# A change to a kernel

A Trainium2 kernel in Tile. Each change is traced through the code before it is run; then its result is given, and at the end why.

## The inputs

From the reference program:

~~~python
D_MODEL = 1024
BATCH = 1
SEQ = 256
DEPTH = 2
N_A_LAYERS = DEPTH // 2
N_B_LAYERS = DEPTH - N_A_LAYERS
N_DENSE_LAYERS = (DEPTH + 1) // 2
N_MOE_LAYERS = DEPTH // 2
SB_HEADS = 16
SB_HEAD_DIM = D_MODEL // SB_HEADS
DIFF_HEADS = 8
DIFF_HEAD_DIM = D_MODEL // (2 * DIFF_HEADS)
DIFF_V_DIM = 2 * DIFF_HEAD_DIM
LAMBDA_INIT_STD = 0.1
ROPE_THETA = 500000.0
ROPE_DIM = DIFF_HEAD_DIM // 4
D_FF_DENSE = 2816
N_EXPERTS = 8
TOP_K = 2
D_FF_EXPERT = 3584
BLOCK = 128
RMS_EPS = 1e-5
kernel_name = "yoco_stickbreaking_diffattn_moe_trunk"
_drawn_inputs = setup_inputs
def setup_inputs(seed: int = 0) -> dict:
    key = jax.random.key(seed)
    ks = jax.random.split(key, 24)
    f32 = jnp.float32
    D = D_MODEL
    def w(k, shape, fan_in):
        return jax.random.normal(k, shape, f32) * (fan_in ** -0.5)
    def gain(k, shape):
        return 1.0 + 0.02 * jax.random.normal(k, shape, f32)
    kv_width = 2 * DIFF_HEADS * DIFF_HEAD_DIM + DIFF_HEADS * DIFF_V_DIM
    return {
        "x": jax.random.normal(ks[0], (BATCH, SEQ, D), f32),
        "sb_norm_g": gain(ks[1], (N_A_LAYERS, D)),
        "sb_w_qkv": w(ks[2], (N_A_LAYERS, D, 3 * SB_HEADS * SB_HEAD_DIM), D),
        "sb_w_o": w(ks[3], (N_A_LAYERS, SB_HEADS * SB_HEAD_DIM, D), SB_HEADS * SB_HEAD_DIM),
        "kv_norm_g": gain(ks[4], (D,)),
        "diff_w_kv": w(ks[5], (D, kv_width), D),
        "diff_norm_g": gain(ks[6], (N_B_LAYERS, D)),
        "diff_w_q": w(ks[7], (N_B_LAYERS, D, 2 * DIFF_HEADS * DIFF_HEAD_DIM), D),
        "diff_lambda_q1": LAMBDA_INIT_STD * jax.random.normal(ks[8], (N_B_LAYERS, DIFF_HEAD_DIM), f32),
        "diff_lambda_k1": LAMBDA_INIT_STD * jax.random.normal(ks[9], (N_B_LAYERS, DIFF_HEAD_DIM), f32),
        "diff_lambda_q2": LAMBDA_INIT_STD * jax.random.normal(ks[10], (N_B_LAYERS, DIFF_HEAD_DIM), f32),
        "diff_lambda_k2": LAMBDA_INIT_STD * jax.random.normal(ks[11], (N_B_LAYERS, DIFF_HEAD_DIM), f32),
        "diff_subln_g": gain(ks[12], (N_B_LAYERS, DIFF_V_DIM)),
        "diff_w_o": w(ks[13], (N_B_LAYERS, DIFF_HEADS * DIFF_V_DIM, D), DIFF_HEADS * DIFF_V_DIM),
        "ffn_norm_g": gain(ks[14], (DEPTH, D)),
        "dense_w_gate_up": w(ks[15], (N_DENSE_LAYERS, D, 2 * D_FF_DENSE), D),
        "dense_w_down": w(ks[16], (N_DENSE_LAYERS, D_FF_DENSE, D), D_FF_DENSE),
        "moe_w_router": w(ks[17], (N_MOE_LAYERS, D, N_EXPERTS), D),
        "moe_w_gate_up": w(ks[18], (N_MOE_LAYERS, N_EXPERTS, D, 2 * D_FF_EXPERT), D),
        "moe_w_down": w(ks[19], (N_MOE_LAYERS, N_EXPERTS, D_FF_EXPERT, D), D_FF_EXPERT),
        "final_norm_g": gain(ks[20], (D,)),
    }
def setup_inputs(seed=0):
    import zlib
    import numpy as np
    out = dict(_drawn_inputs(seed))
    spreads = {}
    factors = {'diff_norm_g': 2.787,
     'diff_lambda_k1': 8.0,
     'diff_lambda_q2': 8.0,
     'final_norm_g': 8.721,
     'diff_subln_g': 3.769}
    for name, (base, spread) in spreads.items():
        noise = np.random.default_rng([zlib.crc32(name.encode()), seed]).standard_normal(out[name].shape)
        drawn = base * np.exp(spread * noise) if base else spread * noise
        out[name] = __import__('jax').numpy.asarray(drawn.astype(out[name].dtype))
    for name, factor in factors.items():
        out[name] = (out[name] * factor).astype(out[name].dtype)
    return out
~~~

## The kernel

This version passes the check below.

~~~python
import math
from contextlib import ExitStack
import numpy as np
import concourse.bass as bass
import concourse.tile as tile
from concourse import mybir
from concourse._compat import with_exitstack
F32 = mybir.dt.float32
F32R = mybir.dt.float32r
I32 = mybir.dt.int32
AF = mybir.ActivationFunctionType
ALU = mybir.AluOpType
AX = mybir.AxisListType
PSUM = bass.MemoryType.PSUM
D = 1024
S = 256
FF = 2816
NE = 8
FE = 3584
EPS = 1e-5
LAMBDA_INIT = 0.8 - 0.6 * math.exp(-0.3)
BIG = 2.0 ** 100
RAW_BUFS = 9
SPLIT_BUFS = 4
_WIDTHS = [("ident", 128), ("mask_a", 128), ("mask_b", 128), ("neg_tri", 128), ("neg_one", 128), ("one", 128),
           ("before", 128), ("slots", 256), ("cos", 32), ("sin", 32), ("less", 64)]
_COLS, _at = {}, 0
for _n, _w in _WIDTHS:
    _COLS[_n] = (_at, _w)
    _at += _w
N_CONST = _at
def make_consts():
    c = np.zeros((128, N_CONST), np.float32)
    def put(name, a):
        lo, w = _COLS[name]
        c[:, lo:lo + w] = np.broadcast_to(a, (128, w))
    i = np.arange(128)
    put("ident", np.eye(128))
    put("mask_a", np.where(i[:, None] < i[None, :], 0.0, -BIG))
    put("mask_b", np.where(i[None, :] <= i[:, None], 0.0, -BIG))
    put("neg_tri", np.where(i[:, None] >= i[None, :], -1.0, 0.0))
    put("neg_one", -1.0)
    put("one", 1.0)
    put("before", i[:, None] < i[None, :])
    put("slots", np.arange(256)[None, :])
    inv = np.float32(500000.0) ** (-np.arange(0, 16, 2, dtype=np.float32) / np.float32(16))
    ang = np.arange(S, dtype=np.float32)[:, None] * inv[None, :].astype(np.float32)
    cos, sin = np.cos(ang), np.sin(ang)
    put("cos", np.concatenate([cos, cos], 1).reshape(2, 128, 16).transpose(1, 0, 2).reshape(128, 32))
    put("sin", np.concatenate([-sin, sin], 1).reshape(2, 128, 16).transpose(1, 0, 2).reshape(128, 32))
    e = np.arange(NE)
    put("less", (e[None, :] < e[:, None]).reshape(1, 64))
    return c
class Clockwork:
    def __init__(self):
        self.now, self.n, self.due = 0, 0, []
    def later(self, steps, fn, *a):
        self.at(self.now + steps, fn, *a)
    def at(self, step, fn, *a):
        self.due.append((step, self.n, fn, a))
        self.n += 1
    def tick(self):
        self.now += 1
        ready = sorted(x[:2] + (k,) for k, x in enumerate(self.due) if x[0] <= self.now)
        for _, n, _ in ready:
            k = next(k for k, x in enumerate(self.due) if x[1] == n)
            _, _, fn, a = self.due.pop(k)
            fn(*a)
    def flush(self):
        while self.due:
            self.tick()
class Stream:
    def __init__(self, nc, raws, parts, items):
        self.nc, self.raws, self.parts, self.items = nc, raws, parts, items
        self.raw, self.split = {}, {}
        self.loaded = self.done = self.used = 0
    def start(self, n=RAW_BUFS):
        while self.loaded < min(n, len(self.items)):
            self._load()
    def _load(self):
        if self.loaded < len(self.items):
            ap = self.items[self.loaded][0]
            t = self.raws.tile([128, ap.shape[1], ap.shape[2]], F32, name="raw")
            self.nc.sync.dma_start(t, ap)
            self.raw[self.loaded] = t
            self.loaded += 1
    def _split(self):
        i, half = divmod(self.done, 2)
        t, by_column = self.raw[i], self.items[i][1]
        a, b = t.shape[1], t.shape[2]
        if by_column:
            b //= 2
            src = t[:, :, half * b:(half + 1) * b]
        else:
            a //= 2
            src = t[:, half * a:(half + 1) * a]
        hi = self.parts.tile([128, a, b], F32R, name="w_hi")
        lo = self.parts.tile([128, a, b], F32R, name="w_lo")
        self.nc.scalar.copy(hi, src)
        self.nc.vector.tensor_tensor(lo, src, hi.bitcast(F32), op=ALU.subtract)
        self.split[self.done] = (hi, lo)
        self.done += 1
        if half:
            del self.raw[i]
            self._load()
    def next(self, ahead=SPLIT_BUFS - 1):
        while self.done < min(self.used + 1 + ahead, 2 * len(self.items)):
            self._split()
        self.used += 1
        return self.split.pop(self.used - 1)
@with_exitstack
def trunk(ctx: ExitStack, tc: tile.TileContext, a, cst, out, dbg=None):
    nc = tc.nc
    dbg = dbg or {}
    ctx.enter_context(tc.manual_schedule())
    consts = ctx.enter_context(tc.tile_pool(name="consts", bufs=1))
    raws = ctx.enter_context(tc.tile_pool(name="raws", bufs=RAW_BUFS))
    parts = ctx.enter_context(tc.tile_pool(name="parts", bufs=SPLIT_BUFS))
    work = Clockwork()
    def up(w, col, width=512):
        v = w[:, col:col + width].rearrange("(c p) f -> p c f", p=128)
        n = 2048 // width
        return [(v[:, k:k + n], False) for k in range(0, 8, n)]
    def down(w, row, rows, by_column):
        v = w[row:row + rows].rearrange("(c p) f -> p c f", p=128)
        if by_column and rows == 512:
            return [(v[:, :, n * 512:(n + 1) * 512], False) for n in range(2)]
        return [(v[:, k:k + 2], by_column) for k in range(0, rows // 128, 2)]
    wqkv, wo_a = a["sb_w_qkv"][0], a["sb_w_o"][0]
    wkv, wq, wo_b = a["diff_w_kv"], a["diff_w_q"][0], a["diff_w_o"][0]
    wgu, wd = a["dense_w_gate_up"][0], a["dense_w_down"][0]
    egu, ed = a["moe_w_gate_up"][0], a["moe_w_down"][0]
    f_chunks = [(f, min(512, FF - f)) for f in range(0, FF, 512)]
    def o_loads(w):
        v = w.rearrange("(c p) f -> p c f", p=128)
        return [(v[:, 4 * k:4 * k + 4, n * 512:(n + 1) * 512], False) for k in range(2) for n in range(2)]
    items = []
    for part, g in ((0, 0), (1, 0), (0, 1), (1, 1), (2, 0), (2, 1)):
        items += up(wqkv, part * D + g * 512)
    items += o_loads(wo_a)
    for k in range(len(f_chunks) + 1):
        if k < len(f_chunks):
            f, n = f_chunks[k]
            items += up(wgu, f, n) + up(wgu, FF + f, n)
        if k:
            items += down(wd, *f_chunks[k - 1], True)
    for g in range(2):
        items += up(wq, g * 512) + up(wkv, g * 512)
    for g in range(2):
        items += up(wkv, D + g * 512)
    items += o_loads(wo_b)
    def moe_items():
        r = []
        order = [(e, f) for e in range(NE) for f in range(0, FE, 512)]
        for k in range(len(order) + 1):
            if k < len(order):
                e, f = order[k]
                r += up(egu[e], f) + up(egu[e], FE + f)
            if k:
                e, f = order[k - 1]
                r += down(ed[e], f, 512, False)
        return r
    items += moe_items()
    h = consts.tile([128, 2, D], F32)
    C = consts.tile([128, N_CONST], F32)
    grow = consts.tile([64, 128], F32)
    grow0 = consts.tile([32, 128], F32)
    ident_r = consts.tile([128, 128], F32R)
    mask_ra = consts.tile([128, 256], F32R)
    mask_rb = consts.tile([128, 256], F32R)
    gcol = consts.tile([128, 64], F32)
    half_neg = consts.tile([128, 16], F32)
    lam_in = consts.tile([128, 4, 64], F32)
    wr = consts.tile([128, 8, NE], F32)
    pos = consts.tile([128, 2, NE], F32)
    rg = consts.tile([128, 2, NE, 2], F32)
    most_i = consts.tile([128, 1], I32)
    def const(name):
        lo, w = _COLS[name]
        return C[:, lo:lo + w]
    ident = const("ident")
    nc.vector.memset(grow, 0.0)
    nc.vector.memset(grow0, 0.0)
    nc.vector.memset(half_neg, -0.5)
    x_in = a["x"][0].rearrange("(t p) d -> p t d", p=128)
    W = Stream(nc, raws, parts, items)
    gains = [a["sb_norm_g"][0], a["ffn_norm_g"][0], a["kv_norm_g"], a["diff_norm_g"][0]]
    nc.scalar.dma_start(grow0[0:8], gains[0].rearrange("(c p) -> c p", p=128))
    nc.sync.dma_start(h[:, :, :512], x_in[:, :, :512])
    nc.scalar.dma_start(ident, cst[:, :128])
    W.start(1)
    nc.sync.dma_start(h[:, :, 512:], x_in[:, :, 512:])
    W.start(2)
    for k in range(1, 4):
        nc.scalar.dma_start(grow[8 * k:8 * k + 8], gains[k].rearrange("(c p) -> c p", p=128))
    nc.scalar.dma_start(grow[32:33], a["diff_subln_g"])
    W.start(3)
    nc.sync.dma_start(C[:, 128:], cst[:, 128:])
    W.start()
    nc.scalar.preload_act_table_set("natural_log_exp_and_others")
    for k, n in enumerate(["q1", "k1", "q2", "k2"]):
        nc.gpsimd.dma_start(lam_in[:, k], a[f"diff_lambda_{n}"].to_broadcast([128, 64]))
    nc.gpsimd.dma_start(wr, a["moe_w_router"][0].rearrange("(c p) e -> p c e", p=128))
    def late_consts():
        p = zt()
        nc.tensor.transpose(p[:, :64], grow, ident[:64, :64])
        nc.vector.tensor_copy(gcol[:, 8:], p[:, 8:64])
        nc.scalar.copy(ident_r, ident)
        for k in range(2):
            nc.scalar.copy(mask_ra[:, k * 128:(k + 1) * 128], const("mask_a"))
            nc.scalar.copy(mask_rb[:, k * 128:(k + 1) * 128], const("mask_b"))
    rms = ctx.enter_context(tc.tile_pool(name="rms", bufs=2))
    def rsqrt(dst, ss, n, width):
        m = rms.tile([128, 16], F32, name="ms")
        nc.vector.tensor_scalar(m[:, :n], ss, 1.0 / width, EPS, op0=ALU.mult, op1=ALU.add)
        nc.gpsimd.tensor_tensor(dst, m[:, :n], half_neg[:, :n], op=ALU.pow)
    def row_scale(r, rq=None):
        ss = rms.tile([128, 2, 2], F32, name="ss")
        for n in range(2):
            squares(ss, n)
        finish_scale(ss, r, rq)
    def squares(ss, n):
        for t in range(2):
            sq = rms.tile([128, 512], F32, name="sq", bufs=1)
            nc.scalar.activation(sq, h[:, t, n * 512:(n + 1) * 512], AF.Square, accum_out=ss[:, n, t:t + 1])
    def finish_scale(ss, r, rq=None):
        nc.vector.tensor_tensor(ss[:, 0], ss[:, 0], ss[:, 1], op=ALU.add)
        rsqrt(r, ss[:, 0], 2, D)
        if rq is not None:
            nc.vector.tensor_scalar(rq, r, 0.125, None, op0=ALU.mult)
    def new_r():
        return rms.tile([128, 2], F32, name="r"), rms.tile([128, 2], F32, name="rq")
    mm = ctx.enter_context(tc.tile_pool(name="mm", bufs=4, space=PSUM))
    zp = ctx.enter_context(tc.tile_pool(name="z", bufs=2, space=PSUM))
    op = ctx.enter_context(tc.tile_pool(name="o", bufs=1, space=PSUM))
    def zt():
        return zp.tile([128, 512], F32, name="z")
    def mt():
        return mm.tile([128, 512], F32, name="mm")
    def mm3(p, xh, xl, wh, wl, start, stop):
        nc.tensor.matmul(p, xh, wh, start=start, stop=False)
        nc.tensor.matmul(p, xh, wl, start=False, stop=False)
        nc.tensor.matmul(p, xl, wh, start=False, stop=stop)
    def split_t(ps, src, dsts, c0, scale):
        p = ps()
        pv = p.rearrange("p (c n) -> p c n", c=2)
        for c in range(2):
            for t in range(2):
                nc.tensor.transpose(pv[:, c, t * 128:(t + 1) * 128], src(t, c), ident)
        for hi, lo, g in dsts:
            if g is None:
                nc.scalar.copy(hi[:, c0:c0 + 2], pv)
                nc.vector.tensor_tensor(lo[:, c0:c0 + 2], pv, hi[:, c0:c0 + 2].bitcast(F32), op=ALU.subtract)
                continue
            for c in range(2):
                col = gcol[:, g + scale * c:g + scale * c + 1]
                nc.scalar.activation(hi[:, c0 + c], pv[:, c], AF.Copy, scale=col)
                nc.vector.scalar_tensor_tensor(lo[:, c0 + c], pv[:, c], col, hi[:, c0 + c].bitcast(F32),
                                               op0=ALU.mult, op1=ALU.subtract)
    def to_t(nat, dst, t):
        p = mt().rearrange("p (c n) -> p c n", c=4)
        for c in range(4):
            nc.tensor.transpose(p[:, c], nat[:, t, c * 128:(c + 1) * 128], ident)
        if t:
            nc.vector.tensor_copy(dst[:, :, t * 128:(t + 1) * 128], p)
        else:
            nc.scalar.copy(dst[:, :, t * 128:(t + 1) * 128], p)
    def project(mm, xh, xl, width=512, nsub=4):
        ps = [mm.tile([128, 512], F32, name="mm") for _ in range(2)]
        a_n = 8 // nsub
        for s in range(nsub):
            wh, wl = W.next()
            for t in range(2):
                for k in range(a_n):
                    c = a_n * s + k
                    mm3(ps[t][:, :width], xh[:, c, t * 128:(t + 1) * 128], xl[:, c, t * 128:(t + 1) * 128],
                        wh[:, k], wl[:, k], c == 0, c == 7)
                work.tick()
        return ps
    def transpose_h(ps, dsts, half):
        for q in range(2):
            transpose_q(ps, dsts, 2 * half + q)
    def transpose_q(ps, dsts, q):
        c0 = 2 * q
        split_t(ps, lambda t, c: h[:, t, (c0 + c) * 128:(c0 + c + 1) * 128],
                [(hi, lo, g + c0) for hi, lo, g in dsts], c0, 1)
    def transpose_later(dsts, half):
        for q in range(2):
            work.later(2 + q, transpose_q, zt, dsts, 2 * half + q)
    def out_project(mm, oh, ol, before_last, between):
        ps = {(n, t): mm.tile([128, 512], F32, name="mm") for n in range(2) for t in range(2)}
        for k in range(2):
            if k:
                before_last()
            for n in range(2):
                for s in range(2):
                    wh, wl = W.next()
                    for t in range(2):
                        for j in range(2):
                            c = 4 * k + 2 * s + j
                            mm3(ps[n, t], oh[:, c, t * 128:(t + 1) * 128], ol[:, c, t * 128:(t + 1) * 128],
                                wh[:, j], wl[:, j], c == 0, c == 7)
                        work.tick()
                if k:
                    for t in range(2):
                        hs = h[:, t, n * 512:(n + 1) * 512]
                        nc.vector.tensor_tensor(hs, ps[n, t], hs, op=ALU.add)
                    between(n)
    xtp = ctx.enter_context(tc.tile_pool(name="xt", bufs=2))
    def new_xt():
        return (xtp.tile([128, 8, S], F32R, name="x_hi"), xtp.tile([128, 8, S], F32R, name="x_lo"))
    with ExitStack() as st:
        qk = st.enter_context(tc.tile_pool(name="qk_a", bufs=2))
        sc = st.enter_context(tc.tile_pool(name="sc_a", bufs=2))
        p = zt()
        nc.tensor.transpose(p[:, :32], grow0, ident[:32, :32])
        nc.vector.tensor_copy(gcol[:, :8], p[:, :8])
        xh, xl = new_xt()
        transpose_h(zt, [(xh, xl, 0)], 0)
        for q in range(2):
            work.later(1 + q, transpose_q, zt, [(xh, xl, 0)], 2 + q)
        r, rq = new_r()
        work.later(4, row_scale, r, rq)
        work.later(6, late_consts)
        oh, ol = new_xt()
        def to_heads(ps, scale, eng, dst):
            nat = qk.tile([128, 2, 512], F32, name="nat", bufs=1)
            for t in range(2):
                if eng == "act":
                    nc.scalar.activation(nat[:, t], ps[t], AF.Copy, scale=scale[:, t:t + 1])
                else:
                    nc.vector.tensor_scalar(nat[:, t], ps[t], scale[:, t:t + 1], None, op0=ALU.mult)
            for t in range(2):
                work.later(2 + t, to_t, nat, dst, t)
        def sb_heads(g, qT, kT, v, first, pace, from_values):
            ws, zs, sps = {}, {}, {}
            ob = {}
            def scores(i):
                pr, r0 = i // 2, 64 * (i % 2)
                z = zs[i] = zt()
                q_, k_ = qT[r0:r0 + 64, pr], kT[r0:r0 + 64, pr]
                nc.tensor.matmul(z.rearrange("p (a b) -> p a b", b=256)[:, :, :128], k_[:, :128],
                                 q_.rearrange("p (a b) -> p a b", b=128), start=True, stop=False,
                                 skip_group_check=True)
                nc.tensor.matmul(z[:, 128:256], k_[:, 128:], q_[:, 128:], start=False, stop=False,
                                 skip_group_check=True)
                nc.tensor.matmul(z[:, :256], ident_r, mask_ra, start=False, stop=False, skip_group_check=True)
                e = sc.tile([128, 384], F32, name="e")
                nc.scalar.activation(e, z[:, :384], AF.Abs)
                nc.scalar.activation(e, e, AF.Exp, scale=-1.0)
                nc.scalar.activation(e, e, AF.Ln, bias=1.0)
                sp = sps[i] = sc.tile([128, 384], F32, name="sp")
                nc.vector.scalar_tensor_tensor(sp, z[:, :384], 0.0, e, op0=ALU.max, op1=ALU.add)
            def weights(i):
                z, sp = zs.pop(i), sps.pop(i)
                nc.tensor.matmul(z[:, :384], const("neg_tri"), sp, start=False, stop=False, skip_group_check=True)
                nc.tensor.matmul(z[:, 256:384], const("neg_one"), sp[:, 128:256], start=False, stop=True,
                                 skip_group_check=True)
                w = ws[i] = qk.tile([128, 384], F32, name="w", bufs=11)
                nc.scalar.activation(w, z[:, :384], AF.Exp)
            def values(i):
                w = ws.pop(i)
                if i == 0:
                    ob[0] = op.tile([128, 512], F32, name="o0")
                    ob[1] = op.tile([128, 512], F32, name="o1")
                c = slice(i * 64, (i + 1) * 64)
                nc.tensor.matmul(ob[0][:, c], w[:, :128], v[:, 0, c], start=i == 0, stop=i == 7,
                                 skip_group_check=True)
                nc.tensor.matmul(ob[1][:, c], w[:, 256:384], v[:, 0, c], start=i == 0, stop=False,
                                 skip_group_check=True)
                nc.tensor.matmul(ob[1][:, c], w[:, 128:256], v[:, 1, c], start=False, stop=i == 7,
                                 skip_group_check=True)
            def finish():
                nat = qk.tile([128, 2, 512], F32, name="nat", bufs=1)
                nc.scalar.copy(nat[:, 0], ob[0])
                nc.vector.tensor_copy(nat[:, 1], ob[1])
                def turn(q):
                    split_t(zt if g else mt, lambda t, c: nat[:, t, (2 * q + c) * 128:(2 * q + c + 1) * 128],
                            [(oh, ol, None)], 4 * g + 2 * q, 0)
                for q in range(2):
                    work.later(1 + q, turn, q)
            for i in range(8):
                k = int(pace * i)
                work.at(first + k, scores, i)
                work.at(first + k + 2, weights, i)
                last = max(first + k + 5, from_values + i // 2)
                work.at(last, values, i)
            work.at(last + 1, finish)
        base = work.now
        vs = [qk.tile([128, 2, 512], F32, name="v") for _ in range(2)]
        for g in range(2):
            qT = qk.tile([128, 4, S], F32, name="qT")
            kT = qk.tile([128, 4, S], F32, name="kT")
            to_heads(project(mm, xh, xl), rq, "act", qT)
            to_heads(project(mm, xh, xl), r, "dve", kT)
            sb_heads(g, qT, kT, vs[g], base + 20 + 16 * g, 2 - 0.25 * g, base + 41 + 8 * g)
        for v in vs:
            ps = project(mm, xh, xl)
            nc.scalar.activation(v[:, 0], ps[0], AF.Copy, scale=r[:, 0:1])
            nc.vector.tensor_scalar(v[:, 1], ps[1], r[:, 1:2], None, op0=ALU.mult)
        x2 = new_xt()
        out_project(mm, oh, ol, work.flush, lambda n: transpose_later([x2 + (8,)], n))
        xh, xl = x2
        nc.scalar.preload_act_table(AF.Silu)
    if "h1" in dbg:
        nc.sync.dma_start(dbg["h1"].rearrange("(t p) d -> p t d", p=128), h)
    with ExitStack() as st:
        fb = st.enter_context(tc.tile_pool(name="f_sb", bufs=2))
        r, _ = new_r()
        work.later(5, row_scale, r)
        hts = {}
        def dense_down(k, after):
            ht, hl = hts.pop(k)
            n_c = f_chunks[k][1] // 128
            for n in range(2):
                ps = [mm.tile([128, 512], F32, name="mm") for _ in range(2)]
                for s in range(n_c // 2):
                    wh, wl = W.next()
                    for t in range(2):
                        for j in range(2):
                            c = 2 * s + j
                            mm3(ps[t], ht[:, c, t * 128:(t + 1) * 128], hl[:, c, t * 128:(t + 1) * 128],
                                wh[:, j], wl[:, j], c == 0, c == n_c - 1)
                        work.tick()
                for t in range(2):
                    hs = h[:, t, n * 512:(n + 1) * 512]
                    nc.vector.tensor_tensor(hs, ps[t], hs, op=ALU.add)
                after(n)
        def turn_f(sg, ht, hl, q):
            split_t(zt, lambda t, c: sg[:, t, (2 * q + c) * 128:(2 * q + c + 1) * 128],
                    [(ht, hl, None)], 2 * q, 0)
        n_f = len(f_chunks)
        xk, xq = new_xt(), None
        for k in range(n_f + 1):
            if k < n_f:
                n = f_chunks[k][1]
                nsub = 4 if n == 512 else 2
                pg = project(mm, xh, xl, n, nsub)
                sg = fb.tile([128, 2, 512], F32, name="sg")
                for t in range(2):
                    nc.scalar.activation(sg[:, t, :n], pg[t][:, :n], AF.Silu, scale=r[:, t:t + 1])
                pu = project(mm, xh, xl, n, nsub)
                for t in range(2):
                    nc.vector.scalar_tensor_tensor(sg[:, t, :n], pu[t][:, :n], r[:, t:t + 1], sg[:, t, :n],
                                                   op0=ALU.mult, op1=ALU.mult)
                ht = fb.tile([128, 4, S], F32R, name="ht_hi")
                hl = fb.tile([128, 4, S], F32R, name="ht_lo")
                hts[k] = (ht, hl)
                for q in range(n // 256):
                    work.later(2 + q, turn_f, sg, ht, hl, q)
            else:
                xq = new_xt()
                nc.scalar.preload_act_table(AF.Exp)
            if k:
                last = k == n_f
                dense_down(k - 1, (lambda n: transpose_later([xq + (24,), xk + (16,)], n)) if last
                           else (lambda n: None))
    if "h2" in dbg:
        nc.sync.dma_start(dbg["h2"].rearrange("(t p) d -> p t d", p=128), h)
    with ExitStack() as st:
        qk = st.enter_context(tc.tile_pool(name="qk_b", bufs=2))
        sc = st.enter_context(tc.tile_pool(name="sc_b", bufs=2))
        r, rq = new_r()
        work.later(5, row_scale, r, rq)
        lam = sc.tile([128, 4], F32, name="lam", bufs=1)
        ls = sc.tile([128, 64], F32, name="ls", bufs=1)
        for k in range(2):
            nc.vector.scalar_tensor_tensor(ls, lam_in[:, 2 * k], 1.0, lam_in[:, 2 * k + 1], op0=ALU.mult,
                                           op1=ALU.mult, accum_out=lam[:, k:k + 1])
        nc.scalar.activation(lam[:, :2], lam[:, :2], AF.Exp)
        nc.vector.tensor_tensor(lam[:, 2:3], lam[:, 1:2], lam[:, 0:1], op=ALU.subtract)
        nc.vector.tensor_scalar(lam[:, 3:4], lam[:, 2:3], -LAMBDA_INIT, None, op0=ALU.add)
        neg_lam = lam[:, 3:4]
        oT = []
        cos4 = const("cos").rearrange("p (t o n) -> p t o n", t=2, o=1)
        sin4 = const("sin").rearrange("p (t o n) -> p t o n", t=2, o=1)
        def to_rotary(ps, scale, dst):
            nat = qk.tile([128, 2, 512], F32, name="nat", bufs=1)
            nc.scalar.activation(nat[:, 0], ps[0], AF.Copy, scale=scale[:, 0:1])
            nc.vector.tensor_scalar(nat[:, 1], ps[1], scale[:, 1:2], None, op0=ALU.mult)
            x4 = nat.rearrange("p t (n d) -> p t n d", d=64)
            rot = sc.tile([128, 2, 8, 16], F32, name="rot", bufs=1)
            nc.vector.tensor_tensor(rot[:, :, :, :8], x4[:, :, :, 8:16],
                                    sin4[:, :, :, :8].to_broadcast([128, 2, 8, 8]), op=ALU.mult)
            nc.vector.tensor_tensor(rot[:, :, :, 8:], x4[:, :, :, :8],
                                    sin4[:, :, :, 8:].to_broadcast([128, 2, 8, 8]), op=ALU.mult)
            nc.vector.tensor_tensor(x4[:, :, :, :16], x4[:, :, :, :16],
                                    cos4.to_broadcast([128, 2, 8, 16]), op=ALU.mult)
            nc.vector.tensor_tensor(x4[:, :, :, :16], x4[:, :, :, :16], rot, op=ALU.add)
            for t in range(2):
                work.later(3 + t, to_t, nat, dst, t)
        tiles = (slice(0, 128), slice(128, 384))
        def diff_heads(g, qT, kT, v, first, pace, from_values):
            es, zs, ws, ob, wts = {}, {}, {}, {}, {}
            def scores(i, j):
                if j == 0:
                    es[i] = ([sc.tile([128, 384], F32, name=f"e{k}", bufs=4 - 2 * k) for k in range(2)],
                             sc.tile([128, 4], F32, name="m"), sc.tile([128, 4], F32, name="s"))
                e, m, s = es[i]
                z = zt()
                q_, k_ = qT[64 * j:64 * j + 64, i], kT[64 * j:64 * j + 64, i]
                nc.tensor.matmul(z[:, :128], q_[:, :128], k_[:, :128], start=True, stop=False, skip_group_check=True)
                nc.tensor.matmul(z[:, 128:384], q_[:, 128:], k_, start=False, stop=False, skip_group_check=True)
                nc.tensor.matmul(z.rearrange("p (a b) -> p a b", b=256)[:, :, :128], ident_r,
                                 mask_rb.rearrange("p (a b) -> p a b", a=2), start=False, stop=True,
                                 skip_group_check=True)
                zs[i, j] = z
            def exps(i, j):
                e, m, s = es[i]
                z = zs.pop((i, j))
                for t in range(2):
                    nc.vector.tensor_reduce(m[:, 2 * j + t:2 * j + t + 1], z[:, tiles[t]], axis=AX.X,
                                            op=ALU.max, negate=True)
                    nc.scalar.activation(e[j][:, tiles[t]], z[:, tiles[t]], AF.Exp,
                                         bias=m[:, 2 * j + t:2 * j + t + 1], accum_out=s[:, 2 * j + t:2 * j + t + 1])
            def weights(i):
                e, _, s = es.pop(i)
                c = sc.tile([128, 4], F32, name="c")
                nc.vector.reciprocal(c, s)
                nc.vector.tensor_scalar(c[:, 2:], c[:, 2:], neg_lam, None, op0=ALU.mult)
                for t in range(2):
                    e0, e1 = e[0][:, tiles[t]], e[1][:, tiles[t]]
                    nc.vector.tensor_scalar(e1, e1, c[:, 2 + t:3 + t], None, op0=ALU.mult)
                    nc.vector.scalar_tensor_tensor(e0, e0, c[:, t:t + 1], e1, op0=ALU.mult, op1=ALU.add)
                ws[i] = e[0]
            def turn(i):
                w = ws.pop(i)
                z = zt() if g else mt()
                for c in range(3):
                    nc.tensor.transpose(z[:, c * 128:(c + 1) * 128], w[:, c * 128:(c + 1) * 128], ident)
                wt = wts[i] = qk.tile([128, 384], F32, name="wt", bufs=7)
                nc.scalar.copy(wt, z[:, :384])
            def values(i):
                w = wts.pop(i)
                if i == 0:
                    ob[0] = op.tile([128, 512], F32, name="o0")
                    ob[1] = op.tile([128, 512], F32, name="o1")
                c = slice(i * 128, (i + 1) * 128)
                nc.tensor.matmul(ob[0][:, c], w[:, :128], v[:, 0, c], start=i == 0, stop=i == 3,
                                 skip_group_check=True)
                nc.tensor.matmul(ob[1][:, c], w[:, 128:256], v[:, 0, c], start=i == 0, stop=False,
                                 skip_group_check=True)
                nc.tensor.matmul(ob[1][:, c], w[:, 256:384], v[:, 1, c], start=False, stop=i == 3,
                                 skip_group_check=True)
            def finish():
                nat = qk.tile([128, 2, 512], F32, name="nat", bufs=1)
                ro = sc.tile([128, 8], F32, name="ro")
                for t in range(2):
                    sq = rms.tile([128, 512], F32, name="sq", bufs=1)
                    ss = sc.tile([128, 4], F32, name="oss")
                    nc.scalar.activation(sq, ob[t], AF.Square)
                    nc.vector.tensor_reduce(ss, sq.rearrange("p (i d) -> p i d", d=128), axis=AX.X, op=ALU.add)
                    rsqrt(ro[:, 4 * t:4 * t + 4], ss, 4, 128)
                def scaled():
                    nc.vector.tensor_scalar(ro, ro, 1.0 - LAMBDA_INIT, None, op0=ALU.mult)
                    for t in range(2):
                        nc.vector.tensor_tensor(nat[:, t].rearrange("p (i d) -> p i d", d=128),
                                                ob[t].rearrange("p (i d) -> p i d", d=128),
                                                ro[:, 4 * t:4 * t + 4, None].to_broadcast([128, 4, 128]), op=ALU.mult)
                work.later(2, scaled)
                def turn_o(q):
                    split_t(zt if g else mt, lambda t, c: nat[:, t, (2 * q + c) * 128:(2 * q + c + 1) * 128],
                            [(oT[0], oT[1], 32)], 4 * g + 2 * q, 0)
                for q in range(2):
                    work.later(4 + q, turn_o, q)
            for i in range(4):
                k = int(pace * i)
                for j in range(2):
                    work.at(first + k + j, scores, i, j)
                    work.at(first + k + j + 1, exps, i, j)
                work.at(first + k + 4, weights, i)
                work.at(first + k + 6, turn, i)
                last = max(first + k + 8, from_values + i // 2)
                work.at(last, values, i)
            work.at(last + 1, finish)
        base = work.now
        vs = [qk.tile([128, 2, 512], F32, name="v") for _ in range(2)]
        for g in range(2):
            qT = qk.tile([128, 4, S], F32, name="qT")
            kT = qk.tile([128, 4, S], F32, name="kT")
            to_rotary(project(mm, *xq), rq, qT)
            if g:
                oT.extend(new_xt())
            to_rotary(project(mm, *xk), r, kT)
            diff_heads(g, qT, kT, vs[g], base + 24 + 14 * g, 3.5 - g, base + 42 + 8 * g)
        for v in vs:
            ps = project(mm, *xk)
            nc.scalar.activation(v[:, 0], ps[0], AF.Copy, scale=r[:, 0:1])
            nc.vector.tensor_scalar(v[:, 1], ps[1], r[:, 1:2], None, op0=ALU.mult)
        gn = qk.tile([128, 2, 512], F32, name="qT")
        nc.gpsimd.dma_start(gn.rearrange("p n d -> p (n d)"), a["ffn_norm_g"][1:2].to_broadcast([128, D]))
        hg = []
        ss = rms.tile([128, 2, 2], F32, name="ss")
        hgs = {}
        pls = []
        def norm_half(n):
            if not pls:
                pls.append(op.tile([128, 512], F32, name="o0"))
            hgs[n] = qk.tile([128, 2, 512], F32, name="kT")
            for t in range(2):
                nc.vector.tensor_tensor(hgs[n][:, t], h[:, t, n * 512:(n + 1) * 512], gn[:, n], op=ALU.mult)
            squares(ss, n)
        def logits_half(n):
            xt = qk.tile([128, 2, 4, 128], F32, name="v")
            for t in range(2):
                p = zt().rearrange("p (c n) -> p c n", c=4)
                for c in range(4):
                    nc.tensor.transpose(p[:, c], hgs[n][:, t, c * 128:(c + 1) * 128], ident)
                if t:
                    nc.vector.tensor_copy(xt[:, t], p)
                else:
                    nc.scalar.copy(xt[:, t], p)
            for t in range(2):
                for c in range(4):
                    nc.tensor.matmul(pls[0][:, 8 * t:8 * t + 8], xt[:, t, c], wr[:, 4 * n + c],
                                     start=n == 0 and t == 0 and c == 0, stop=n == 1 and c == 3,
                                     skip_group_check=True)
        def split_half(n):
            if not hg:
                hg.extend(x.rearrange("p c k -> p (c k)").rearrange("p (t d) -> p t d", t=2) for x in new_xt())
            hg_hi, hg_lo = hg
            for t in range(2):
                cols = slice(n * 512, (n + 1) * 512)
                nc.scalar.copy(hg_hi[:, t, cols], hgs[n][:, t])
                nc.vector.tensor_tensor(hg_lo[:, t, cols], hgs[n][:, t], hg_hi[:, t, cols].bitcast(F32),
                                        op=ALU.subtract)
        def after_o(n):
            if n == 0:
                work.later(1, norm_half, 0)
                work.later(3, logits_half, 0)
                work.later(3, split_half, 0)
            else:
                norm_half(1)
        out_project(mm, *oT, work.flush, after_o)
        work.flush()
        logits_half(1)
        r, _ = new_r()
        finish_scale(ss, r)
        lg = sc.tile([128, 2, NE], F32, name="lg", bufs=1)
        for t in range(2):
            nc.vector.tensor_scalar(lg[:, t], pls[0][:, 8 * t:8 * t + 8], r[:, t:t + 1], None, op0=ALU.mult)
        li = lg[:, :, :, None].to_broadcast([128, 2, NE, NE])
        lj = lg[:, :, None, :].to_broadcast([128, 2, NE, NE])
        gtr = sc.tile([128, 2, NE, NE], F32, name="gtr", bufs=1)
        eqr = sc.tile([128, 2, NE, NE], F32, name="eqr", bufs=1)
        less = const("less").rearrange("p (o i j) -> p o i j", o=1, i=NE).to_broadcast([128, 2, NE, NE])
        nc.vector.tensor_tensor(eqr, lj, li, op=ALU.is_equal)
        nc.vector.tensor_tensor(eqr, eqr, less, op=ALU.mult)
        nc.vector.tensor_tensor(gtr, lj, li, op=ALU.is_gt)
        nc.vector.tensor_tensor(gtr, gtr, eqr, op=ALU.add)
        rank = sc.tile([128, 2, NE], F32, name="rank", bufs=1)
        nc.vector.tensor_reduce(rank, gtr, axis=AX.X, op=ALU.add)
        sel = sc.tile([128, 2, NE], F32, name="sel", bufs=1)
        nc.vector.tensor_scalar(sel, rank, 2.0, None, op0=ALU.is_lt)
        pc = op.tile([128, 512], F32, name="o1")
        for t in range(2):
            o = pc[:, 8 * t:8 * t + 8]
            nc.tensor.matmul(o, const("before"), sel[:, t], start=t == 0, stop=not t, skip_group_check=True)
        nc.tensor.matmul(pc[:, 8:16], const("one"), sel[:, 0], start=False, stop=True, skip_group_check=True)
        for t in range(2):
            nc.tensor.matmul(pc[:, 16:24], const("one"), sel[:, t], start=False, stop=bool(t), skip_group_check=True)
        sel2 = sel.rearrange("p t e -> p (t e)")
        pos2 = pos.rearrange("p t e -> p (t e)")
        nc.vector.scalar_tensor_tensor(pos2, pc[:, :16], 1.0, sel2, op0=ALU.add, op1=ALU.mult)
        nc.vector.tensor_scalar(pos2, pos2, -1.0, None, op0=ALU.add)
        def gates():
            most = sc.tile([128, 1], F32, name="most", bufs=1)
            nc.vector.tensor_reduce(most, pc[:, 16:24], axis=AX.X, op=ALU.max)
            nc.vector.tensor_copy(most_i, most)
            top = sc.tile([128, 2], F32, name="top", bufs=1)
            tot = sc.tile([128, 2], F32, name="tot", bufs=1)
            nc.vector.tensor_reduce(top, lg, axis=AX.X, op=ALU.max, negate=True)
            for t in range(2):
                nc.scalar.activation(lg[:, t], lg[:, t], AF.Exp, bias=top[:, t:t + 1])
            nc.scalar.preload_act_table(AF.Silu)
            nc.vector.tensor_tensor(lg, lg, sel, op=ALU.mult)
            nc.vector.tensor_reduce(tot, lg, axis=AX.X, op=ALU.add)
            nc.vector.reciprocal(tot, tot)
            for t in range(2):
                nc.vector.tensor_copy(rg[:, t, :, 0], r[:, t:t + 1].to_broadcast([128, NE]))
                nc.vector.tensor_scalar(rg[:, t, :, 1], lg[:, t], tot[:, t:t + 1], None, op0=ALU.mult)
        split_half(1)
        hg_hi, hg_lo = hg
        gates()
    if "h3" in dbg:
        nc.sync.dma_start(dbg["h3"].rearrange("(t p) d -> p t d", p=128), h)
    eb = ctx.enter_context(tc.tile_pool(name="expert", bufs=2))
    x_all = [x.rearrange("p c (e n) -> p e c n", e=2) for x in new_xt()]
    def gt():
        return zt()
    def tt():
        return mm.tile([128, 512], F32, name="mm")
    gf = eb.tile([128, D], F32, name="gf", bufs=1)
    nc.gpsimd.dma_start(gf, a["final_norm_g"].rearrange("(o d) -> o d", o=1).to_broadcast([128, D]))
    def experts(slot0, W, tick_hook=None):
        chunks = [(e, f) for e in range(NE) for f in range(0, FE, 512)]
        per = FE // 512
        xs, acc, hts = {}, {}, {}
        def choose(e):
            x = xs[e] = {}
            x["s"] = eb.tile([128, 2, 128], F32R, name="pick")
            x["st"] = eb.tile([128, 2, 128], F32R, name="pick_t")
            x["hi"], x["lo"] = (v[:, e % 2] for v in x_all)
            x["rg"] = eb.tile([128, 2], F32, name="rge")
            slots = const("slots")[:, slot0:slot0 + 128]
            for t in range(2):
                nc.vector.tensor_scalar(x["s"][:, t], slots, pos[:, t, e:e + 1], None, op0=ALU.is_equal)
        def gather(e, q):
            x = xs[e]
            p = gt().rearrange("p (c n) -> p c n", c=4)
            n = 0
            for c in range(4):
                col = slice((4 * q + c) * 128, (4 * q + c + 1) * 128)
                for src in (hg_hi, hg_lo):
                    for t in range(2):
                        nc.tensor.matmul(p[:, c], src[:, t, col], x["s"][:, t], start=n == 0, stop=n % 4 == 3,
                                         skip_group_check=True)
                        n += 1
            hi, lo = x["hi"][:, 4 * q:4 * q + 4], x["lo"][:, 4 * q:4 * q + 4]
            nc.scalar.copy(hi, p)
            nc.vector.tensor_tensor(lo, p, hi.bitcast(F32), op=ALU.subtract)
        def slot_scales(e):
            x = xs[e]
            p = gt()
            s = x["s"].bitcast(F32)
            for t in range(2):
                nc.tensor.matmul(p[:, :2], s[:, t], rg[:, t, e], start=t == 0, stop=bool(t), skip_group_check=True)
            for t in range(2):
                nc.tensor.transpose(p[:, 128 * (t + 1):128 * (t + 2)], s[:, t], ident)
            nc.vector.tensor_copy(x["rg"], p[:, :2])
            nc.scalar.copy(x["st"], p[:, 128:384].rearrange("p (t n) -> p t n", t=2))
        def half_project(x):
            p = mm.tile([128, 512], F32, name="mm")
            for s in range(4):
                wh, wl = W.next()
                for k in range(2):
                    c = 2 * s + k
                    mm3(p, x["hi"][:, c], x["lo"][:, c], wh[:, k], wl[:, k], c == 0, c == 7)
                work.tick()
            return p
        def turn(k, hh):
            p = tt().rearrange("p (c n) -> p c n", c=4)
            for c in range(4):
                nc.tensor.transpose(p[:, c], hh[:, c * 128:(c + 1) * 128], ident)
            hi = eb.tile([128, 4, 128], F32R, name="he_hi")
            lo = eb.tile([128, 4, 128], F32R, name="he_lo")
            hts[k] = (hi, lo)
            nc.scalar.copy(hi, p)
            nc.vector.tensor_tensor(lo, p, hi.bitcast(F32), op=ALU.subtract)
        def expert_down(k):
            e, f = chunks[k]
            if f == 0:
                acc[e] = [op.tile([128, 512], F32, name=f"o{n}") for n in range(2)]
            hi, lo = hts.pop(k)
            for j in range(4):
                wh, wl = W.next()
                for n in range(2):
                    cols = slice(n * 512, (n + 1) * 512)
                    mm3(acc[e][n], hi[:, j], lo[:, j], wh[:, 0, cols], wl[:, 0, cols], f == 0 and j == 0,
                        f == FE - 512 and j == 3)
                work.tick()
        def give_back(e):
            x, ps = xs.pop(e), acc.pop(e)
            yh = eb.tile([128, D], F32R, name="ye_hi", bufs=1)
            yl = eb.tile([128, D], F32R, name="ye_lo", bufs=1)
            gate = x["rg"][:, 1:2]
            for n in range(2):
                cols = slice(n * 512, (n + 1) * 512)
                nc.scalar.activation(yh[:, cols], ps[n], AF.Copy, scale=gate)
                nc.vector.scalar_tensor_tensor(yl[:, cols], ps[n], gate, yh[:, cols].bitcast(F32), op0=ALU.mult,
                                               op1=ALU.subtract)
            def put(n, t):
                cols = slice(n * 512, (n + 1) * 512)
                p = gt()
                nc.tensor.matmul(p, x["st"][:, t], yh[:, cols], start=True, stop=False)
                nc.tensor.matmul(p, x["st"][:, t], yl[:, cols], start=False, stop=True)
                nc.vector.tensor_tensor(h[:, t, cols], p, h[:, t, cols], op=ALU.add)
            for n in range(2):
                for t in range(2):
                    work.later(2 + 2 * n + t, put, n, t)
        def prepare(e, at):
            work.later(at, choose, e)
            work.later(at + 1, gather, e, 0)
            work.later(at + 3, gather, e, 1)
            work.later(at + 5, slot_scales, e)
        choose(0)
        gather(0, 0)
        gather(0, 1)
        slot_scales(0)
        for k in range(len(chunks) + 1):
            if k < len(chunks):
                e, f = chunks[k]
                x = xs[e]
                if f == 512 * (per - 2) and e + 1 < NE:
                    prepare(e + 1, 1)
                pg = half_project(x)
                sg = eb.tile([128, 512], F32, name="sge")
                nc.scalar.activation(sg, pg, AF.Silu, scale=x["rg"][:, 0:1])
                pu = half_project(x)
                nc.vector.scalar_tensor_tensor(sg, pu, x["rg"][:, 0:1], sg, op0=ALU.mult, op1=ALU.mult)
                work.later(3, turn, k, sg)
            else:
                work.tick()
            if k:
                expert_down(k - 1)
                if chunks[k - 1][1] == FE - 512:
                    give_back(chunks[k - 1][0])
        work.flush()
    experts(0, W)
    if "h4" in dbg:
        nc.sync.dma_start(dbg["h4"].rearrange("(t p) d -> p t d", p=128), h)
    n_most = nc.values_load(most_i[0:1, 0:1], min_val=0, max_val=S)
    with tc.If(n_most > 128):
        again = Stream(nc, raws, parts, moe_items())
        again.start()
        experts(128, again)
    r, _ = new_r()
    row_scale(r)
    for t in range(2):
        nc.vector.scalar_tensor_tensor(h[:, t], h[:, t], r[:, t:t + 1], gf, op0=ALU.mult, op1=ALU.mult)
        nc.sync.dma_start(out[0, t * 128:(t + 1) * 128], h[:, t])
_INS = ["x", "sb_norm_g", "sb_w_qkv", "sb_w_o", "kv_norm_g", "diff_w_kv", "diff_norm_g", "diff_w_q",
        "diff_lambda_q1", "diff_lambda_k1", "diff_lambda_q2", "diff_lambda_k2", "diff_subln_g", "diff_w_o",
        "ffn_norm_g", "dense_w_gate_up", "dense_w_down", "moe_w_router", "moe_w_gate_up", "moe_w_down",
        "final_norm_g"]
def kernel(**inputs):
    import concourse.bacc as bacc
    from concourse.bass_utils import run_bass_kernel_spmd
    nc = bacc.Bacc("TRN2", target_bir_lowering=False, num_devices=1)
    arrays = {f"in_{n}": np.ascontiguousarray(inputs[n]) for n in _INS}
    arrays["in_consts"] = make_consts()
    aps = {k: nc.dram_tensor(k, v.shape, mybir.dt.from_np(v.dtype), kind="ExternalInput").ap()
           for k, v in arrays.items()}
    out = nc.dram_tensor("out", (1, S, D), F32, kind="ExternalOutput").ap()
    with tile.TileContext(nc) as tc:
        trunk(tc, {n: aps[f"in_{n}"] for n in _INS}, aps["in_consts"], out)
    r = run_bass_kernel_spmd(nc, [arrays], core_ids=[0])
    return r.results[0]["out"]
~~~

## The check

Each version is built for the chip and then run in the instruction-level simulator with its race detector on. The run must end, and the outputs must be finite and agree with the reference within bounds. A version can fail by a data race, a semaphore race, a deadlock, NaN or inf, wrong values, a read of memory that it has not written, or a refusal by the build. The simulator fills memory that was never written with NaN and refuses most reads of bytes that still belong to an earlier tile. Tile gives a tile its slot at its first write; tiles of one tag take their slots in the order in which the code first writes them, while other ready work may be reordered; a deadlock over slots is found when the kernel is built.

## Change 1, to the kernel above

~~~diff
--- before.py
+++ after.py
@@ -130,7 +130,7 @@
     wkv, wq, wo_b = a["diff_w_kv"], a["diff_w_q"][0], a["diff_w_o"][0]
     wgu, wd = a["dense_w_gate_up"][0], a["dense_w_down"][0]
     egu, ed = a["moe_w_gate_up"][0], a["moe_w_down"][0]
-    f_chunks = [(f, min(512, FF - f)) for f in range(0, FF, 512)]
+    f_chunks = [(0, 256)] + [(f, 512) for f in range(256, FF, 512)]
     def o_loads(w):
         v = w.rearrange("(c p) f -> p c f", p=128)
         return [(v[:, 4 * k:4 * k + 4, n * 512:(n + 1) * 512], False) for k in range(2) for n in range(2)]
@@ -214,11 +214,8 @@
         m = rms.tile([128, 16], F32, name="ms")
         nc.vector.tensor_scalar(m[:, :n], ss, 1.0 / width, EPS, op0=ALU.mult, op1=ALU.add)
         nc.gpsimd.tensor_tensor(dst, m[:, :n], half_neg[:, :n], op=ALU.pow)
-    def row_scale(r, rq=None):
-        ss = rms.tile([128, 2, 2], F32, name="ss")
-        for n in range(2):
-            squares(ss, n)
-        finish_scale(ss, r, rq)
+    def new_ss():
+        return rms.tile([128, 2, 2], F32, name="ss")
     def squares(ss, n):
         for t in range(2):
             sq = rms.tile([128, 512], F32, name="sq", bufs=1)
@@ -320,7 +317,10 @@
         for q in range(2):
             work.later(1 + q, transpose_q, zt, [(xh, xl, 0)], 2 + q)
         r, rq = new_r()
-        work.later(4, row_scale, r, rq)
+        ss = new_ss()
+        work.later(3, squares, ss, 0)
+        work.later(4, squares, ss, 1)
+        work.later(5, finish_scale, ss, r, rq)
         work.later(6, late_consts)
         oh, ol = new_xt()
         def to_heads(ps, scale, eng, dst):
@@ -399,7 +399,11 @@
             nc.scalar.activation(v[:, 0], ps[0], AF.Copy, scale=r[:, 0:1])
             nc.vector.tensor_scalar(v[:, 1], ps[1], r[:, 1:2], None, op0=ALU.mult)
         x2 = new_xt()
-        out_project(mm, oh, ol, work.flush, lambda n: transpose_later([x2 + (8,)], n))
+        ss = new_ss()
+        def after_a(n):
+            transpose_later([x2 + (8,)], n)
+            work.later(4, squares, ss, n)
+        out_project(mm, oh, ol, work.flush, after_a)
         xh, xl = x2
         nc.scalar.preload_act_table(AF.Silu)
     if "h1" in dbg:
@@ -407,7 +411,7 @@
     with ExitStack() as st:
         fb = st.enter_context(tc.tile_pool(name="f_sb", bufs=2))
         r, _ = new_r()
-        work.later(5, row_scale, r)
+        work.later(6, finish_scale, ss, r)
         hts = {}
         def dense_down(k, after):
             ht, hl = hts.pop(k)
@@ -430,7 +434,11 @@
             split_t(zt, lambda t, c: sg[:, t, (2 * q + c) * 128:(2 * q + c + 1) * 128],
                     [(ht, hl, None)], 2 * q, 0)
         n_f = len(f_chunks)
-        xk, xq = new_xt(), None
+        xk, xq = new_xt(), []
+        ss_b = new_ss()
+        def after_f(n):
+            transpose_later([tuple(xq) + (24,)], n)
+            work.later(4, squares, ss_b, n)
         for k in range(n_f + 1):
             if k < n_f:
                 n = f_chunks[k][1]
@@ -449,27 +457,30 @@
                 for q in range(n // 256):
                     work.later(2 + q, turn_f, sg, ht, hl, q)
             else:
-                xq = new_xt()
+                xq.extend(new_xt())
                 nc.scalar.preload_act_table(AF.Exp)
             if k:
                 last = k == n_f
-                dense_down(k - 1, (lambda n: transpose_later([xq + (24,), xk + (16,)], n)) if last
-                           else (lambda n: None))
+                dense_down(k - 1, after_f if last else lambda n: None)
     if "h2" in dbg:
         nc.sync.dma_start(dbg["h2"].rearrange("(t p) d -> p t d", p=128), h)
     with ExitStack() as st:
         qk = st.enter_context(tc.tile_pool(name="qk_b", bufs=2))
         sc = st.enter_context(tc.tile_pool(name="sc_b", bufs=2))
         r, rq = new_r()
-        work.later(5, row_scale, r, rq)
+        work.later(6, finish_scale, ss_b, r, rq)
+        for q in range(4):
+            work.later(4 + q, transpose_q, zt, [xk + (16,)], q)
         lam = sc.tile([128, 4], F32, name="lam", bufs=1)
         ls = sc.tile([128, 64], F32, name="ls", bufs=1)
-        for k in range(2):
-            nc.vector.scalar_tensor_tensor(ls, lam_in[:, 2 * k], 1.0, lam_in[:, 2 * k + 1], op0=ALU.mult,
-                                           op1=ALU.mult, accum_out=lam[:, k:k + 1])
-        nc.scalar.activation(lam[:, :2], lam[:, :2], AF.Exp)
-        nc.vector.tensor_tensor(lam[:, 2:3], lam[:, 1:2], lam[:, 0:1], op=ALU.subtract)
-        nc.vector.tensor_scalar(lam[:, 3:4], lam[:, 2:3], -LAMBDA_INIT, None, op0=ALU.add)
+        def lambdas():
+            for k in range(2):
+                nc.vector.scalar_tensor_tensor(ls, lam_in[:, 2 * k], 1.0, lam_in[:, 2 * k + 1], op0=ALU.mult,
+                                               op1=ALU.mult, accum_out=lam[:, k:k + 1])
+            nc.scalar.activation(lam[:, :2], lam[:, :2], AF.Exp)
+            nc.vector.tensor_tensor(lam[:, 2:3], lam[:, 1:2], lam[:, 0:1], op=ALU.subtract)
+            nc.vector.tensor_scalar(lam[:, 3:4], lam[:, 2:3], -LAMBDA_INIT, None, op0=ALU.add)
+        work.later(12, lambdas)
         neg_lam = lam[:, 3:4]
         oT = []
         cos4 = const("cos").rearrange("p (t o n) -> p t o n", t=2, o=1)
@@ -815,7 +826,10 @@
         again.start()
         experts(128, again)
     r, _ = new_r()
-    row_scale(r)
+    ss = new_ss()
+    for n in range(2):
+        squares(ss, n)
+    finish_scale(ss, r)
     for t in range(2):
         nc.vector.scalar_tensor_tensor(h[:, t], h[:, t], r[:, t:t + 1], gf, op0=ALU.mult, op1=ALU.mult)
         nc.sync.dma_start(out[0, t * 128:(t + 1) * 128], h[:, t])
~~~

### Trace

1. The diff in order, without judgement.
 - `f_chunks` becomes (0,256), (256,512), …, (2304,512). It feeds `items`, `project`, `turn_f` and `dense_down`.
 - `row_scale` is removed and `new_ss` added, under tag `ss` in pool `rms`, bufs 2.
 - Phase A: `squares` at +3 and +4, `finish_scale` at +5.
 - After `out_project` of phase A: `after_a(n)` queues `transpose_later` and `squares(ss, n)` at +4; `finish_scale` is queued at +6.
 - Dense: `xq` becomes a list; `ss_b`, `after_f`; `xk` is no longer filled in the last `dense_down`.
 - Phase B: `finish_scale(ss_b)` at +6, `transpose_q` of `xk` at +4..+7, `lambdas` at +12.
 - Tail: `row_scale` written out.

2. Chunks. 256+5·512 = 2816 = FF, so six chunks as before. For k=0, `up(wgu,0,256)` has n = 2048//256 = 8, hence one item [128,8,256], which gives two splits of 4 rows; `nsub` is 2 and `a_n` is 4, which agrees. `down(wd,0,256,True)` has rows 256, so one item [128,2,1024] split by column into two [128,2,512]. `dense_down(0)` has n_c=2: one `W.next()` per n, two in all. For rows 512, two items [128,4,512] make four splits of [2,512], and n_c//2=2 for each of two n consumes four. The item order uses the same `f_chunks`, so the stream stays aligned. Raw tiles are all 2048 columns.

3. Does the short first chunk starve the schedule? `turn_f` for chunk 0 is due +2 after pu is projected. Before `dense_down(0)` comes chunk 1: pg 4 subs × one tick = 4 ticks, so `work.tick` runs once per s (it is inside `for s`, after the t loop). pg+pu of chunk 1 give 8 ticks, and the turn at +2 is done. For the last chunk k=5, `turn_f` q=0,1 are queued at +2, +3, but at k=6 there is no projection before `dense_down(5)`. `dense_down(5)` pops `hts[5]` and reads `ht[:, 0..3]` at once.

4. Tick placement in `dense_down`: `work.tick()` is indented under `for t`, beside `for j`. The indentation shows `for t in range(2):` then `for j` then, at the level of `for j`, `work.tick()`, so it runs once per t. `project` has the same layout: `for k` and `work.tick()` both sit inside `for t`. So project ticks 8 times with nsub=4, 4 times with nsub=2; step 3's count is corrected. `half_project` ticks 4 times.

5. The last chunk again. At iteration k=5: pg, pu, queue `turn_f` at +2 and +3, then `dense_down(4)`: 2 n × 2 s × 2 t = 8 ticks. Both turns run there. Then at k=6 `dense_down(5)` reads a written `ht`. For k=0 there is no down; k=1 projects 16 ticks before `dense_down(0)`. `ht` has bufs 2: `hts[1]` is written in `dense_down(0)`; `ht` 0 slot is reused by chunk 2, whose turn runs in `dense_down(1)`. That writes slot 0 after `dense_down(0)`'s reads. No cycle.

6. Chunk 0 timing for r: `r` must be written before `activation(sg, pg, Silu, scale=r)`. `after_a(1)` is called at the end of `out_project`, when now = T. Queued: transposes T+2, T+3, `squares(1)` T+4; then `finish_scale` at T+6. `after_a(0)` was queued 4 ticks earlier (s 2 × t 2), so its squares fall at T. Chunk 0's pg runs only 4 ticks with nsub=2, reaching T+4. The code then emits `nc.scalar.activation(sg[...], scale=r[:, t:t+1])` before `finish_scale` runs at T+6, inside pu.

7. Is r then unwritten when read? In the former code chunk 0 had width 512 and 8 ticks, so `row_scale` at T+5 was emitted before the activation. Between `out_project` and the loop no tick or flush occurs: `preload_act_table`, `new_r`, `new_xt`, `new_ss` and the dbg branch add none. Does `flush` intervene? `work.flush` is called as `before_last`, at k=1 before the last n loops, so earlier. Thus now counts from T: pg of chunk 0 does s=0: t=0 T+1, t=1 T+2; s=1: T+3, T+4. Due entry T+6 is not ready.

8. Check `xh` in the same window: pg s=0 reads c=0..3, s=1 reads c=4..7. The q=0,1 transposes were queued at T−4+2, T−4+3, done before T. q=2 (c 4,5) is due T+2, q=3 (c 6,7) due T+3. In s=1, t=0 matmuls over c=4..7 are emitted after tick T+2 and before T+3. q=3 has not been emitted, so `xh[:, 6]` and `xh[:, 7]` are read at t=0 before their write in the code. In the former nsub=4 layout s=3 (c 6,7) begins after T+6, so it was covered.

9. What does Tile do with a read preceding any write? The `x2` tile has tag `x_hi`, taking its slot at first write; q=0 already wrote c 0,1, so the tile has a slot. Program order defines dependencies, so the matmul on `xh[:, 6:8]` reads bytes that this tile has not written: the slot held the phase-A input `xh` (released) or NaN. `r` likewise: a fresh tile with no write at all when read. Both are reads of unwritten memory. The `x_hi` case comes first in code order.

10. Remaining places. Phase A: first project has 8 ticks; `finish_scale` at +5 precedes `to_heads`. Phase B: `after_f(1)` at U gives squares at U+4, `finish_scale` U+6, r and rq used after 8 ticks. `xk` transposes at U+4..U+7 precede its projection at U+8. `lambdas` at U+12 precede weights at +28. `ss` tags: phase A, `after_a`, `ss_b`, MoE, tail: each third reuse follows the older tile's `finish_scale`; closes. `tuple(xq)` is evaluated after `extend`.

11. Weighing: the decisive faults are in dense chunk 0. At s=1, t=0 the matmuls read columns 6 and 7 of `xh`/`xl` ahead of `transpose_q(…, 3)`, and the Silu reads `r` ahead of `finish_scale`. Both follow from the tick counts on every schedule. The expected failure is a read of memory not written for that tile, or still holding the earlier tile's data, possibly reported at build when `r` has no slot. NaN would be a consequence rather than the first report.

Verdict before the run: it reads memory that it has not written, or goes out of bounds (chance of passing: 3 in 100).

### Result

The version read memory that it had not written, or went out of bounds.

~~~text
RuntimeError: Attempt to read data for sbuf tensor x_hi_971 (id: 166) accessed memory that's potentially conflicting with
  - x_hi_140 (line 308, id: 29)
~~~

## Trying a fix

Step 8 found it: `x_hi_971` is likely `x2`, read in columns 6 and 7 before `transpose_q` writes them, over bytes of `x_hi_140` (line 308). Step 7's unwritten `r` shares the cause. A full first chunk cures both, keeping the last chunk full.

~~~diff
--- before.py
+++ after.py
@@ -131,5 +131,5 @@
     wgu, wd = a["dense_w_gate_up"][0], a["dense_w_down"][0]
     egu, ed = a["moe_w_gate_up"][0], a["moe_w_down"][0]
-    f_chunks = [(0, 256)] + [(f, 512) for f in range(256, FF, 512)]
+    f_chunks = [(0, 512), (512, 256)] + [(f, 512) for f in range(768, FF, 512)]
     def o_loads(w):
         v = w.rearrange("(c p) f -> p c f", p=128)
~~~

The first gate projection again has 8 ticks: columns 6 and 7, due at T+3, precede its fourth quarter after T+6, and `r`, due at T+6, precedes the Silu at T+8. Widths sum to 2816 in six chunks. Chunk 0's turns run within the short chunk's gate projection; chunk 2's fit the four ticks of `dense_down(1)`. The main remaining risk is a hidden fault in the phase B delays, whose counts agree. Chance of passing: 91 in 100.

The patched version passed the check.

The run confirms that a full first chunk closes the reported read (the patched version was not run on a chip). It cures the fault, and by the tick count closes `r` too, though no message showed that read. It gives up the short chunk's first place and keeps the last chunk full. A `work.flush()` before the dense loop would also order both, untested, and give up their place between the matmuls of the first projection.

## Why change 1 failed

The rule is emission order: by the code, a queued write cannot feed a read emitted before it. In the passing kernel, chunk 0 had `nsub` 4, so the last quarter of `xh` and `xl` was read after T+6, later than its write at T+3.

A chip would compute wrong values (not run): by the code, those matmuls multiply phase A bytes, and the correct writes come later.

The trace in hindsight. Step 8 decided it, with step 9 giving the older tile's data; the message agrees and settles step 9's "(released) or NaN" in favour of an earlier tile's bytes.

Step 3 is false: "pg 4 subs × one tick = 4 ticks". The tick is inside `for t`, so a 512-wide pg makes 8, and pg plus pu 16; step 4 corrects the count for one projection.

Step 11's "possibly reported at build when `r` has no slot" was a guess; the `x_hi` read was reported. The second fault, the Silu's read of `r` ahead of `finish_scale` in steps 6 and 7, stands in the failing code by the tick count, though the message does not show it.

To carry over. Where producers are queued on a tick clock and a change alters a delay, the ticks that come before a read or the slices that it takes (here through the first chunk's width), recount them, and check that each queued write is emitted before the first read that needs it.
